# A change to a kernel

A Trainium2 kernel in raw Bass. Each change is traced through the code before it is run; then its result is given, and at the end why.

## The inputs

From the reference program:

~~~python
D_MODEL = 1024
BATCH = 1
SEQ = 256
DEPTH = 2
N_Q_HEADS = 8
N_KV_HEADS = 2
HEAD_DIM = 128
Q_GROUP = N_Q_HEADS // N_KV_HEADS
ATTN_WIDTH = N_Q_HEADS * HEAD_DIM
KV_WIDTH = N_KV_HEADS * HEAD_DIM
ROPE_AXIS_DIM = HEAD_DIM // 2
ROPE_THETA = 10000.0
GRID_W = 64
Q_BLOCK = 128
LRU_WIDTH = D_MODEL
LRU_BLOCKS = 8
LRU_BLOCK_W = LRU_WIDTH // LRU_BLOCKS
CONV_WIDTH = 4
CONV_PAD_LEFT = 2
CONV_PAD_RIGHT = 1
LRU_C = 8.0
N_BRANCHES = 2
IN_WIDTH = ATTN_WIDTH + 2 * KV_WIDTH + 2 * LRU_WIDTH + N_BRANCHES * D_MODEL
D_FF = 2816
N_EXPERTS = 8
TOP_K = 2
EXPERT_FF = 3584
N_DENSE = (DEPTH + 1) // 2
N_MOE = DEPTH // 2
N_MOD = 6
NORM_EPS = 1e-6
MEM_LEN = 256
MLA_HEADS = 6
MLA_NOPE = 64
MLA_ROPE = 32
MLA_V = 64
MLA_Q_RANK = 256
MLA_KV_RANK = 128
DIFF_HEADS = 6
DIFF_HD = 32
MOBA_HEADS = 4
MOBA_HD = 64
MOBA_BLOCK = 256
MOBA_TOPK = 3
MOBA_Q_CHUNK = 32
CROSS_HEADS = 4
CROSS_HD = D_MODEL // CROSS_HEADS
D_FF_2 = 4 * D_MODEL
EPS = 1e-6
NEG = -1e30
C_Q = MLA_Q_RANK
def setup_inputs(seed=0):
    out = dict(first_inputs(seed))
    for name, value in second_inputs(seed + 1).items():
        if name != "x":
            out[name + "_2"] = value
    return out
def setup_inputs(seed=0):
    import zlib
    import numpy as np
    out = dict(_drawn_inputs(seed))
    spreads = {}
    factors = {'q_norm_gain': 7.28,
     'k_norm_gain': 8.0,
     'lru_b_a': 8.0,
     'lru_b_x': 7.102,
     'router_b': 5.774,
     'attn_norm_2': 3.421,
     'mla_q_norm_2': 8.0,
     'mla_kv_norm_2': 8.0,
     'diff_lambda_q1_2': 3.888,
     'diff_lambda_k1_2': 8.0,
     'diff_sub_norm_2': 5.497,
     'cross_norm_2': 8.0,
     'mem_norm_2': 8.0,
     'final_norm_2': 2.878}
    for name, (base, spread) in spreads.items():
        noise = np.random.default_rng([zlib.crc32(name.encode()), seed]).standard_normal(out[name].shape)
        drawn = base * np.exp(spread * noise) if base else spread * noise
        out[name] = __import__('jax').numpy.asarray(drawn.astype(out[name].dtype))
    for name, factor in factors.items():
        out[name] = (out[name] * factor).astype(out[name].dtype)
    return out
~~~

## The kernel

This version passes the check below. Parts that the changes do not touch are left out, as marked.

~~~python
from contextlib import ExitStack
import math
import numpy as np
import concourse.bass as bass
from concourse import mybir
F32 = mybir.dt.float32
F32R = mybir.dt.float32r
I32 = mybir.dt.int32
ACT = mybir.ActivationFunctionType
ALU = mybir.AluOpType
X = mybir.AxisListType.X
P = 128
T = 256
TT = T // P
D = 1024
KD = D // P
# ... lines 17 to 27 left out
HALF_LINE = 16
# ... lines 29 to 44 left out
SLOT = 4096
# ... lines 46 to 104 left out
    (name, c), half = MIX_ITEMS[n // 2], n % 2
# ... lines 106 to 127 left out
    for p, (what, g, half) in enumerate(pieces):
# ... lines 129 to 140 left out
    cut = events.index(("piece", 3 * 2 * GROUPS - 5, "up", GROUPS - 1, 1)) + 1
# ... lines 142 to 301 left out
        for half in range(2):
# ... lines 303 to 413 left out
        self.first_half, self.slot, self.ready, self.before = [], [], [], []
# ... lines 415 to 448 left out
        for half in range(2):
# ... lines 450 to 457 left out
    grid_w, theta, half = 64, 10000.0, HD // 4
# ... lines 459 to 465 left out
    half = ROPE // 2
    f = np.float32
    return np.power(f(10000.0), -np.arange(half, dtype=f) / f(half)).astype(f).reshape(1, half)
def program(nc, I, out):
    plan, stream = Tiles(), Stream()
    with ExitStack() as ctx:
# ... lines 472 to 477 left out
        ring_mem = ctx.enter_context(nc.sbuf_tensor("ring", [P, RING_A, SLOT], F32))
        ring_end = nc.sbuf_base
        ctx.enter_context(nc.sbuf_tensor("half_line", [P, HALF_LINE], F32))
        arena_offset = nc.sbuf_base
        arena = ctx.enter_context(nc.sbuf_tensor("arena", [P, arena_cols], F32))
        def rounded(name, at, *shape):
            return nc.alloc_sbuf_tensor_at(name, [P, *shape], F32R, offset=arena_offset + 4 * at)
        ps = ctx.enter_context(nc.psum_tensor("ps", [P, 8, 512], F32))
        class Region:
            def __init__(self, start, size):
                self.pos, self.end = start, start + size
            def cut(self, *shape):
                n = int(np.prod(shape))
                v = arena[:, self.pos:self.pos + n]
                self.pos += n
                assert self.pos <= self.end, "the arena is full"
                if len(shape) == 1:
                    return v
                names = "abcd"[:len(shape)]
                return v.rearrange(f"p ({' '.join(names)}) -> p {' '.join(names)}",
                                   **dict(zip(names, shape)))
# ... lines 499 to 501 left out
        lru_at = everything.pos
        everything.cut(2 * SLOT + HALF_LINE)
# ... lines 504 to 524 left out
        lru = Region(lru_at, 2 * SLOT)
        rg, ig, ag, tg = (lru.cut(KD, T) for _ in range(4))
        xn = Region(lru_at, 2 * SLOT).cut(TT, D)
        rows = Region(lru_at + SLOT, SLOT).cut(6, P)
        PADDED = T + 3
        xrp = Region(lru_at + SLOT, SLOT).cut(KD, PADDED)
        late_slots = [arena[:, lru_at + i * SLOT:lru_at + (i + 1) * SLOT] for i in range(2)]
# ... lines 532 to 539 left out
        qT_at = one.pos
        qT = one.cut(HEADS, T)
        kT = one.cut(KV_HEADS, T)
        one.cut(HALF_LINE)
        sg_at = one.pos
        one.cut(2 * KD * T + HALF_LINE)
        pp_at = one.pos
        pp = one.cut(5, 512)
        one.cut(HALF_LINE)
# ... lines 549 to 554 left out
        rope_tmp = Region(qT_at, 2560).cut(3, 10 * 2 * 32)
        squares = Region(qT_at, 2560).cut(2, ATTN + KVW)
        h_fwd = Region(qk_at, 2560).cut(KD, T)
        gains1 = Region(pp_at + 2048 + HALF_LINE, 512).cut(2, HD)
        attnT = qT
        g_attn = Region(sg_at, 2048).cut(KD, T)
        g_lru = Region(qk_at, 2560).cut(KD, T)
        mix_hi = rounded("mix_hi", -SLOT - HALF_LINE, 2, 2048)
        mix_hi_early, mix_hi_late = rounded("mix_hi_early", sg_at, 2048), rounded("mix_hi_late", pp_at + HALF_LINE, 2048)
        hT_hi, hT_lo = rounded("hT_hi", sg_at + 2048 + HALF_LINE, KD, T), rounded("hT_lo", TT * D, KD, T)
        merged_hi, merged_lo = rounded("merged_hi", sg_at + 2048 + HALF_LINE, KD, T), rounded("merged_lo", TT * D, KD, T)
        attn_hi, attn_lo = rounded("attn_hi", lru_at + SLOT + KD * T, KD, T), rounded("attn_lo", qT_at, KD, T)
        lru_hi = rounded("lru_hi", lru_at + SLOT, KD, T)
        lru_lo = rounded("lru_lo", gx_at, KD, T)
        mod_row = Region(TT * D, KD * T).cut(4, 512)
        tmp1 = Region(free_at + 2048 + D, D).cut(2, 512)
        tmpT = Region(free_at + 2048, 2048).cut(2, 512)
        hid = Region(qk_at, 3072)
        silu_b, hg = hid.cut(4, T), hid.cut(4, T)
        expert = Region(free_at + 2048, free_size - 2048)
        hidden_split_moe = rounded("hidden_split_moe", free_at, 2, 512)
        xn_moe = expert.cut(TT, D)
        to_slots = Region(rope1_at, TT * P).cut(TT, P)
        to_tokens_at = expert.pos
        to_tokens = expert.cut(T)
        slot_index = expert.cut(P)
        y_at = expert.pos
        y_slots = expert.cut(D)
        weighted = Region(y_at, TT * P).cut(TT, P)
        y_hi_at = expert.pos
        expert.cut(512)
        route_at = expert.pos
        silu_moe, hidden_moe = expert.cut(512), expert.cut(512)
        hi_at = expert.pos
        expert.cut(HI_BUFFERS, 2048)
        y_hi, y_lo = rounded("y_hi", y_hi_at, 512), rounded("y_lo", y_at, 2, 512)
        last_y_hi = rounded("last_y_hi", route_at, 2, 512)
        to_tokens_hot = rounded("to_tokens_hot", to_tokens_at, T)
        slot_weight = sums[:, 0, 0:1]
        weights_hi = rounded("weights_hi", hi_at + HALF_LINE, HI_BUFFERS, 2048)
        ring_rest = nc.alloc_sbuf_tensor_at("ring_rest", [P, RING_A, SLOT], F32R,
                                            offset=ring_end - 4 * RING_A * SLOT)
        late_rest = rounded("late_rest", lru_at, 2, SLOT)
        xg_hi, xg_lo = rounded("xg_hi", TT * D, KD, P), rounded("xg_lo", TT * D + KD * P, KD, P)
        xg = Region(TT * D + KD * P, KD * P).cut(KD, P)
        before_me, all_ones = (Region(y_at + i * P, P).cut(P) for i in range(2))
        gain_row = Region(TT * D, D).cut(D)
        rpp = Region(route_at, 1024)
        rw = rpp.cut(KD, EXPERTS)
        rb = rpp.cut(EXPERTS)
        comb = Region(small_at, 22).cut(TT, TURNS)
        place = Region(small_at + 22, 24).cut(TT, TURNS + 1)
        rsm_at = Region(small_at + 46, 114)
        lg, eq, cum, w1, w2, top = (rsm_at.cut(TT, EXPERTS) for _ in range(6))
        gap = rsm_at.cut(EXPERTS)
        more = rsm_at.cut(EXTRA).bitcast(I32)
        expert_of = rsm_at.cut(EXTRA).bitcast(I32)
        l2, top2, chosen = (rpp.cut(TT, EXPERTS) for _ in range(3))
        ones8, n_tokens, crowded, nth_crowded = (rpp.cut(EXPERTS) for _ in range(4))
        picked = rpp.cut(EXTRA, EXPERTS)
        of_turn = rpp.cut(2 * TT + 1, EXTRA, EXPERTS)
        of_turn_sum = rpp.cut(2 * TT + 1, EXTRA)
        two = Region(free_at, free_size)
        mask = two.cut(TT, T)
        dist = two.cut(TT, T)
        rope2 = two.cut(2, TT, ROPE // 2)
        inv_freq = two.cut(ROPE // 2)
        pipe_at = two.pos
        pipe = two.cut(8, 512)
        scores2 = [pipe[:, i, :] for i in range(2)]
        probs2 = [pipe[:, 2 + i, :] for i in range(4)]
        probsT2 = [pipe[:, 6 + i, :] for i in range(2)]
        xn2 = Region(pipe_at, 4096).cut(TT, D)
        cross_at = two.pos
        cqn = two.cut(TT, A_END)
        qh = two.cut(TT, MLA_H, QKD)
        kvh = two.cut(TT, MLA_H, NOPE + MLA_V)
        ka = two.cut(TT, MLA_H, QKD)
        qaT = two.cut(MLA_H, T)
        kaT = two.cut(MLA_H, T)
        dqkT = two.cut(2 * DW // P, T)
        dv = two.cut(TT, DIFF_H, 2 * DIFF_HD)
        mqkT = two.cut(2 * MW // P, T)
        mv = two.cut(TT, MW)
        ob = two.cut(TT, DIFF_H, 2 * DIFF_HD)
        latent_junk = Region(pipe_at, 4096).cut(TT, DW)
        osq = Region(cross_at, TT * A_END).cut(TT, DIFF_H, 2 * DIFF_HD)
        oT = hT
        cqT = Region(pipe_at + 2048, 1024).cut(3, T)
        ropeA = Region(pipe_at, 2048).cut(4, MLA_H * ROPE // 2)
        ckr = Region(pipe_at + 1024, 64).cut(TT, ROPE)
        mem = Region(lru_at, 2 * SLOT)
        mem_nat, memT, ckT, cv = mem.cut(TT, D), mem.cut(KD, T), mem.cut(KD, T), mem.cut(TT, D)
        gained = Region(lru_at + TT * D, TT * D).cut(TT, D)
        gained_junk = Region(lru_at + 2 * TT * D, 2 * TT * D).cut(2 * TT, D)
        cqTT = Region(cross_at, 2048).cut(KD, T)
        tmp2 = Region(pipe_at, 1024).cut(2, 512)
# ... lines 652 to 669 stand in the diff
        posk, posq = setup2.cut(T), setup2.cut(TT)
        lams = setup2.cut(L, 4, DIFF_HD)
        ang = setup2.cut(6, TT, ROPE // 2)
        lprod = setup2.cut(2 * L, DIFF_HD)
        def mix_rounded(n):
            if n % HI_MIX < 2:
                return mix_hi[:, n % HI_MIX]
            return (mix_hi_early if n < MIX_AT["sg", 0] else mix_hi_late)[:, :]
        def place_mem(n, of):
            s, half = stream.slot[n], stream.first_half[n] % 2
            return of(s)[:, 2048 * half:2048 * half + 2048]
        def mix_piece(l, n):
            name, c = MIX_ITEMS[n // 2]
            at = stream.at[name, l, c, n % 2]
            cols = lambda v: v.rearrange("p (k n) -> p k n", k=KD // 2)
            return at, cols(place_mem(at, slot_mem)), cols(place_mem(at, rest_mem)), cols(mix_rounded(n))
        def piece_2(l, n):
            name, c, a, z = PIECES_2[n]
            at = stream.at[(name, l, c) if name in ("o2", "cq", "co") else (name, l)]
            width, buf = WIDTH_2.get(name, 512), buffer_2(n)
            hi = {"early": hi_early_2, "late": hi_late_2}[buf] if isinstance(buf, str) else mix_hi[:, buf]
            return at, *(of(stream.slot[at])[:, a * width:z * width] for of in (slot_mem, rest_mem)), \
                hi[:, 0:(z - a) * width]
        def last_in_buffer_2(l, n):
            same = [m for m in range(n) if buffer_2(m) == buffer_2(n)]
            if same:
                return done_key_2(l, same[-1])
            if buffer_2(n) == "late":
                return ("tro", l, 1)
            if l:
                return ("mlp", 0, FF2 // P // 2 - 1)
            return ("moe_down" if buffer_2(n) == "early" else "moe_up", TURNS - 1, GROUPS - 1)
        value = plan.value
        ready = [sem(f"slot{h // 2}_{h % 2}_landed") for h in range(2 * RING_B)]
        pe_done = sem("pe_done")
        emptied = {"act": sem("act_emptied"), "dve": sem("dve_emptied")}
        acc_emptied = sem("acc_emptied")
        def slot_mem(s):
            return ring_mem[:, s, :] if s < RING_A else late_slots[s - RING_A]
        def rest_mem(s):
            return ring_rest[:, s, :] if s < RING_A else late_rest[:, s - RING_A, :]
        def bank(key):
            return ps[:, 4 + plan.bank[key] % 4, :]
        def acc(t, c):
            return ps[:, 2 * t + c, :]
        def wait_emptied(eng, key):
            eng.wait_ge(emptied[plan.who[key]], plan.nth[key])
        def full(eng, key):
            eng.wait_ge(pe_done, value[key])
            return bank(key)
        def source(key):
            at = stream.at[key]
            mem = slot_mem(stream.slot[at])
            def part(w, a):
                mem, rows = place_mem(at, slot_mem), D // 2 * key[-1]
                return (mem.rearrange("p (k n) -> p k n", k=KD // 2),
                        w[rows:rows + D // 2].rearrange("(k p) n -> p k n", p=P)[:, :, a:a + 512])
            def cols(w, a, b):
                n = b - a
                k = w.shape[0] // P
                return (mem[:, 0:k * n].rearrange("p (k n) -> p k n", k=k),
                        w.rearrange("(k p) n -> p k n", p=P)[:, :, a:b])
            def deep(w, a, b):
                m = (b - a) // P
                return (mem[:, 0:m * D].rearrange("p (m n) -> p m n", m=m),
                        w[a:b].rearrange("(m p) n -> p m n", p=P))
            name, l = key[0], key[1]
            if name == "mod":
                a = key[2] * D + key[3] * 512
                return [part(I["w_mod"][l], a)]
            starts = {"qkv": 0, "xr": ATTN + 2 * KVW, "gx": ATTN + 2 * KVW + D,
                      "sg": ATTN + 2 * KVW + 2 * D}
            if name in starts:
                a = starts[name] + 512 * key[2]
                return [part(I["w_in"][l], a)]
            if name == "lru":
                n, mem = KD * P, place_mem(at, slot_mem)
                return [(mem[:, i * n:(i + 1) * n].rearrange("p (b j) -> p b j", b=KD),
                         w[l][key[2]].rearrange("b i j -> i b j"))
                        for i, w in enumerate((I["lru_w_a"], I["lru_w_x"]))]
            if name in ("ya", "yl", "wo"):
                w = I[{"ya": "w_o_attn", "yl": "w_o_lru", "wo": "w_out"}[name]][l]
                return [part(w, 512 * key[2])]
# ... lines 753 to 763 left out
                return [cols(I["w_in_2"][l], DQ + 512, DV)]
            if name == "dv":
                return [cols(I["w_in_2"][l], DV, MQ)]
            if name == "mqk":
                return [cols(I["w_in_2"][l], MQ, MV)]
            if name == "mv":
                return [cols(I["w_in_2"][l], MV, MV + MW)]
            if name == "u":
                nq, nk = MLA_H * QKD, MLA_H * (NOPE + MLA_V)
                return [(mem[:, 0:2 * nq].rearrange("p (k n) -> p k n", k=2),
                         I["mla_w_uq_2"][l].rearrange("(k p) n -> p k n", p=P)),
                        (mem[:, 2 * nq:2 * nq + nk], I["mla_w_ukv_2"][l])]
            if name in ("o2", "cq", "co"):
                w = I[{"o2": "w_out_2", "cq": "cross_wq_2", "co": "cross_wo_2"}[name]][l]
                return [cols(w, 512 * key[2], 512 * key[2] + 512)]
            if name in ("ck", "cv"):
                a = (D if name == "cv" else 0) + 512 * key[2]
                return [cols(I["cross_wkv_2"][l], a, a + 512)]
            if name == "w1":
                return [cols(I["mlp_w1_2"][l], 512 * key[2], 512 * key[2] + 512)]
            assert name == "w2", key
            return [deep(I["mlp_w2_2"][l], 512 * key[2], 512 * key[2] + 512)]
        def expert_source(what, e, g, mem):
            w = I[{"gate": "moe_w_gate", "up": "moe_w_up", "down": "moe_w_down"}[what]][0]
            one_e = w[bass.ds(e, 1)]
            if what == "down":
                return (mem.rearrange("p (m n) -> p m n", m=4),
                        one_e[:, 512 * g:512 * g + 512, :].rearrange("e (m p) n -> p (e m) n", p=P))
            return (mem.rearrange("p (k n) -> p k n", k=KD),
                    one_e[:, :, 512 * g:512 * g + 512].rearrange("e (k p) n -> p (e k) n", p=P))
        def extra_turns(eng):
            eng.wait_ge(sem("extra_turns_known"), 1)
            return eng.value_load(more[0:1, 0:1], min_val=0, max_val=EXTRA)
        def expert_of_turn(eng, e):
            return eng.value_load(expert_of[0:1, bass.ds(e - EXPERTS, 1)], min_val=0, max_val=EXPERTS - 1)
        def over_turns(eng, turn, skipped):
            with eng.Fori(1, EXPERTS) as e:
                turn(e)
            extra = extra_turns(eng)
            with eng.Fori(EXPERTS, TURNS) as e:
                with eng.If(extra - e > -EXPERTS):
                    turn(e)
                with eng.Else():
                    skipped(e)
        turn_steps = value["moe_gate", 1, 0] - value["moe_gate", 0, 0]
        turn_empties = {who: plan.nth[name, 1, 0] - plan.nth[name, 0, 0]
                        for who, name in (("act", "moe_gate"), ("dve", "moe_up"))}
        def nth_at(key_of, e, back=0):
            key = key_of(1)
            n = turn_empties[plan.who[key]]
            return (plan.nth[key] - (1 + back) * n) + e * n
        def step_at(key_of, e, back=0):
            return (value[key_of(1)] - (1 + back) * turn_steps) + e * turn_steps
        def of_turn_at(first, per_turn, e, back=0):
            return (first - back * per_turn) + e * per_turn
        moe_head, moe_tail = head_and_tail()
        moe_pieces = [at[1:] for kind, *at in moe_head + moe_tail if kind == "piece"]
        n_pieces = len(moe_pieces)
        per_slot = 3 * GROUPS // RING_B
        def piece_slot(p):
            what, g, half = moe_pieces[p]
            return stream.at["moe", what, 0, g]
        def piece_cols(mem, p):
            what, g, half = moe_pieces[p]
            return mem[:, half * 2048:(half + 1) * 2048]
        def piece_done(p, e):
            name, g = piece_key(*moe_pieces[p % n_pieces])
            return (value[name, 0, g] - (turn_steps if p < 0 else 0)) + e * turn_steps
        steps_mlp, steps_ffn = mlp_steps(), ffn_steps()
        def ffn_piece(n):
            kind, j = steps_ffn[n]
            if kind == "in":
                items = [("ffn_gate", j // 4), ("ffn_up", j // 4)]
                width = min(512, FF - 512 * (j // 4))
                halves = [slot_mem(stream.slot[stream.at[item]])[:, 0:KD * width]
                          .rearrange("p (k n) -> p k n", k=KD)[:, :, (j % 4) * P:(j % 4 + 1) * P] for item in items]
            else:
                items = [("ffn_down", j // 2)] * 2
                mem = slot_mem(stream.slot[stream.at[items[0]]])
                halves = [mem[:, (2 * (j % 2) + i) * D:(2 * (j % 2) + i + 1) * D]
# ... lines 844 to 850 stand in the diff
        def ffn_value(n):
            kind, j = steps_ffn[n]
            return value[("ffn" if kind == "in" else "ffn_out", j)]
        def piece(l, n):
            kind, j = steps_mlp[n]
            item = ("w1" if kind == "in" else "w2", l, j // 2)
            mem = slot_mem(stream.slot[stream.at[item]])
            if kind == "in":
                raw = mem.rearrange("p (k n) -> p k n", k=KD)[:, :, (j % 2) * 256:(j % 2 + 1) * 256]
                halves = [raw[:, 4 * i:4 * i + 4] for i in range(2)]
            else:
                halves = [mem[:, (2 * (j % 2) + i) * D:(2 * (j % 2) + i + 1) * D]
                          .rearrange("p (k n) -> p k n", k=4) for i in range(2)]
            return item, halves, len(steps_ffn) + len(steps_mlp) * l + n
        def piece_part(number, part, half, as_read):
            v = w_split[number % 2][:, part, half * 1024:(half + 1) * 1024]
            if as_read:
                v = v.bitcast(F32)
            return v.rearrange("p (k n) -> p k n", k=4)
        def piece_step(l, n):
            kind, j = steps_mlp[n]
            return value[("mlp" if kind == "in" else "mlp_down", l, j)]
        block = ctx.enter_context(nc.Block())
        @block.sync
        def _(sp):
            for t in range(TT):
                sp.dma_start(x[:, t], I["x"][0, t * P:(t + 1) * P, :]).then_inc(sem(f"x_landed_{t}"), 16)
            def load(n):
                if stream.items[n][0] == "hold":
                    return
                if stream.before[n]:
                    sp.wait_ge(pe_done, max(value[stream.last_read[b]] for b in stream.before[n]))
                for dst, src in source(stream.items[n]):
                    sp.dma_start(dst, src).then_inc(ready[stream.first_half[n]], 16)
            for n in range(stream.before_experts):
                load(n)
            per_turn = 3 * GROUPS
            slot_per_turn = 16 * per_turn // RING_B
            def load_turn(turn, expert, first):
                for i in range(per_turn):
                    n = stream.before_experts + i
                    s = stream.slot[n]
                    if not first:
                        before = stream.last_read[stream.before[n + per_turn][-1]]
                        sp.wait_ge(pe_done, (value[before] - turn_steps) + turn * turn_steps)
                    elif stream.before[n]:
                        sp.wait_ge(pe_done, max(value[stream.last_read[b]] for b in stream.before[n]))
                    else:
                        sp.wait_ge(sem("lru_dir_done"), 2 * L)
                        sp.wait_ge(sem("xn_ready"), 3 * 2 * L)
                    what, g = expert_slots()[i]
                    dst, src = expert_source(what, expert, g, slot_mem(s))
                    sp.dma_start(dst, src).then_inc(ready[2 * s], 16)
            def skip_turn(e):
                for n in range(stream.before_experts + per_turn - RING_B, stream.before_experts + per_turn):
                    s = stream.slot[n]
                    sp.wait_ge(ready[2 * s], (stream.ready[n] - slot_per_turn) + e * slot_per_turn)
                    sp.sem_inc(ready[2 * s], slot_per_turn)
            load_turn(0, 0, True)
            with sp.Fori(1, EXPERTS) as e:
                load_turn(e, e, False)
            extra = extra_turns(sp)
            with sp.Fori(EXPERTS, TURNS) as e:
                with sp.If(extra - e > -EXPERTS):
                    load_turn(e, expert_of_turn(sp, e), False)
                with sp.Else():
                    skip_turn(e)
            sp.wait_ge(pe_done, value["moe_up", TURNS - 1, GROUPS - 1])
            sp.dma_start(gain_row, I["final_gain"].rearrange("(o n) -> o n", o=1).partition_broadcast(P))\
                .then_inc(sem("final_gain_landed"), 16)
            for n in range(stream.before_experts + TURNS * per_turn, len(stream.items)):
                load(n)
            for t in range(TT):
                sp.wait_ge(sem("out_ready"), t + 1)
                sp.dma_start(out[0, t * P:(t + 1) * P, :], x[:, t]).then_inc(sem("out_stored"), 16)
            sp.wait_ge(sem("out_stored"), 16 * TT)
        @block.gpsimd
        def _(pool):
            chain = [0]
            def link(ins):
# ... lines 931 to 987 left out
        def _(pe):
# ... lines 989 to 1210 left out
            def memory_product(l, key, part, parts=2):
                if part == 0:
# ... lines 1213 to 1217 left out
                if key[0] == "ck":
                    mm = mm_T(b[:, part * T:(part + 1) * T], w, (2 * (key[2] % 2) + part) * P, memT)
                else:
                    t = key[3]
                    for k in range(part * KD // parts, (part + 1) * KD // parts):
                        mm = pe.matmul(b, memT[:, k, t * P:(t + 1) * P], w[:, k, :],
                                       start=(k == 0), stop=(k == KD - 1))
                if part == parts - 1:
                    done(mm)
            def attention(units, b, l, scores, values, out_T):
                n = len(units)
                probs, probsT = (probs1, probsT1) if b == 1 else (probs2, probsT2)
                for s in range(n + 3):
# ... lines 1231 to 1241 left out
                    if b == 2 and fill_at(s) is not None:
                        item, part, parts = fill_at(s)
                        memory_product(l, memory_steps(l)[item], part, parts)
# ... lines 1245 to 1292 left out
            first_modulation(1)
            first_modulation(2)
            pe.wait_ge(sem("rows_landed"), 16 * L * 14)
            for i, n in enumerate((V1N, V1N, BMN, BMN, V2N)):
                mm = pe.transpose(ps[:, 0, 96 * i + 16:96 * i + 16 + n], rows[0:n, i, :], ident[0:n, 0:n])
            done(mm)
            first_modulation(3)
            for l in range(L):
                if l:
                    keep_busy(open_bank(("tr1", l, 0)), 8)
                    turn("tr1", l, xn, "xn_ready", 3 * 2 * l)
                    pe.wait_ge(acc_emptied, acc_uses[0])
                    keep_busy(acc(0, 0), 14)
                h_split = (hT_hi, hT_lo)
                def lru_gates(d):
                    w = half_weights(("lru", l, d)).rearrange("p (g b j) -> p g b j", g=2, b=KD)
                    for b in range(KD):
                        if d == 0:
                            pe.wait_ge(sem("xc_ready"), KD * l + b + 1)
                        o = open_bank(("lru", l, d, b))
                        for g in range(2):
                            mm = pe.matmul(o[:, g * T:(g + 1) * T], w[:, g, b, :], xc[:, b, :],
                                           start=True, stop=True)
                        done(mm)
                for c in range(3):
                    mix_nat(l, c, h_split)
                    modulation(l, c)
                for c in range(2):
                    mix_T("xr", l, c, h_split)
                    modulation(l, 3 + c)
                mix_T("gx", l, 0, h_split)
                modulation(l, 5)
                lru_gates(0)
                pe.wait_ge(sem("roped"), l + 1)
                for j in range(5):
                    b = open_bank(("trq", l, j))
                    for i in range(2):
                        for t in range(TT):
                            h = 2 * j + i
                            mm = pe.transpose(b[:, i * T + t * P:i * T + (t + 1) * P],
                                              qk[:, t, h * HD:(h + 1) * HD], ident)
                    done(mm)
                wait_emptied(pe, ("trq", l, 4))
                attention([("gqa", h) for h in range(HEADS)], 1, l,
                          lambda u, half: [(qT[:, u[1], :], kT[:, u[1] // GROUP, :])],
                          lambda u, kt, i: v1[:, kt, (u[1] // GROUP) * HD:(u[1] // GROUP + 1) * HD],
                          lambda u: [(0, P, 0)])
                mix_T("gx", l, 1, h_split)
                modulation(l, 6)
                mix_T("sg", l, 0, h_split)
                modulation(l, 7)
                lru_gates(1)
                mix_T("sg", l, 1, h_split)
                modulation(l, 8)
                mix_T("sg", l, 2, h_split)
                mix_T("sg", l, 3, h_split)
                modulation(l, 9)
                pe.wait_ge(sem("attn_split_ready"), l + 1)
                for c in range(2):
                    mix_T("ya", l, c, (attn_hi, attn_lo))
                    modulation(l, 10 + c)
                pe.wait_ge(sem("lru_split_ready"), l + 1)
                for c in range(2):
                    mix_T("yl", l, c, (lru_hi, lru_lo))
                modulation(l, 12)
                mix_out(l, (merged_hi, merged_lo))
                keep_busy(open_bank(("tr2", l, 0)), 8)
                turn("tr2", l, xn if l == 0 else xn_moe, "xn_ready", 3 * (2 * l + 1))
                pe.wait_ge(acc_emptied, acc_uses[0])
                keep_busy(acc(0, 0), 3 if l else 12)
                hT_ready("tr2", l)
                def down(w, act, m, first, last):
                    for t in range(TT):
                        for c in range(2):
                            mm = pe.matmul(acc(t, c), act[:, t * P:(t + 1) * P], w[:, m, c * 512:(c + 1) * 512],
                                           start=first, stop=last)
                    return mm
                if l == 0:
                    for n, (kind, j) in enumerate(steps_ffn):
                        pe.wait_ge(sem("rest_ready"), 2 * n + 2)
# ... lines 1373 to 1379 stand in the diff
                                        pe.wait_ge(sem("ffn_hT_split_ready"), k // 2 + 1)
                                    for q, (sw, sx) in enumerate(parts):
                                        mm = pe.matmul(b[:, g * T:(g + 1) * T], w[:, sw, g, k, :],
                                                       (hT_hi_ffn, hT_lo)[sx][:, k, :], start=(k == 0 and q == 0),
                                                       stop=(k == KD - 1 and q == 2))
                        else:
# ... lines 1386 to 1392 stand in the diff
                                                 w[:, sw, m, c * 512:(c + 1) * 512],
                                                 start=(j == 0 and m == 0 and q == 0),
                                                 stop=(j == FT // 2 - 1 and m == 1 and q == 2))
                            if j < FT // 2 - 1:
                                for m in range(2):
                                    for t in range(TT):
                                        for q in range(3):
                                            for c in range(2):
                                                mm = out_part(t, c, m, q)
                            else:
                                for t, c in BY_TILE:
                                    for m in range(2):
                                        for q in range(3):
                                            mm = out_part(t, c, m, q)
                                    if (t, c) != BY_TILE[-1]:
                                        done(mm)
                        done(mm)
                    acc_uses[0] += 1
            pe.wait_ge(sem("router_landed"), 32)
            b = open_bank(("rt",))
            for t in range(TT):
                for k in range(KD):
                    mm = pe.matmul(b[:, t * EXPERTS:(t + 1) * EXPERTS], hT[:, k, t * P:(t + 1) * P], rw[:, k, :],
                                   start=(k == 0), stop=(k == KD - 1))
            done(mm)
            keep_busy(acc(0, 0), 9)
            pe.wait_ge(sem("route_constants"), 3)
            pe.wait_ge(sem("chosen_ready"), 1)
            b = open_bank(("pos",))
            pe.matmul(b[:, 0:EXPERTS], before_me, chosen[:, 0], start=True, stop=True)
            pe.matmul(b[:, EXPERTS:2 * EXPERTS], before_me, chosen[:, 1], start=True, stop=False)
            pe.matmul(b[:, EXPERTS:2 * EXPERTS], all_ones, chosen[:, 0], start=False, stop=True)
            pe.matmul(b[:, 2 * EXPERTS:3 * EXPERTS], all_ones, chosen[:, 0], start=True, stop=False)
            done(pe.matmul(b[:, 2 * EXPERTS:3 * EXPERTS], all_ones, chosen[:, 1], start=False, stop=True))
            base_acc = acc_uses[0]
            def open_at(key_of, e):
                before = plan.rotation[plan.bank[key_of(1)] - 4]
                who = plan.who[before]
                pe.wait_ge(emptied[who], (plan.nth[before] - turn_empties[who]) + e * turn_empties[who])
                return bank(key_of(1))
            def scatter(b, t, c, y_part):
                hot = to_tokens_hot[:, t * P:(t + 1) * P]
                pe.matmul(b, hot, y_part, start=True, stop=False)
                done(pe.matmul(b, hot, y_lo[:, c], start=False, stop=True))
            def gather(open_tile):
                for half in range(2):
                    b = open_tile(half)
                    for i in range(4):
                        k = 4 * half + i
                        for t in range(TT):
                            mm = pe.matmul(b[:, i * P:(i + 1) * P], xn_moe[:, t, k * P:(k + 1) * P],
                                           to_slots[:, t], start=(t == 0), stop=(t == 1))
                    done(mm)
            def expert_part(events, e, back=0):
                def project(b, p, g):
                    pe.wait_ge(sem("moe_rest_ready"), (p + 1) + e * n_pieces)
                    if p < 2:
                        pe.wait_ge(sem("xg_split_ready"), (p + 1) + e * 2)
                    hi = weights_hi[:, p % HI_BUFFERS].rearrange("p (k n) -> p k n", k=KD // 2)
                    lo = piece_cols(rest_mem(stream.slot[piece_slot(p)]), p).rearrange("p (k n) -> p k n", k=KD // 2)
                    half = moe_pieces[p][2]
                    for i in range(KD // 2):
                        k = half * KD // 2 + i
                        pe.matmul(b, xg_hi[:, k, :], hi[:, i, :], start=(k == 0), stop=False)
                        pe.matmul(b, xg_hi[:, k, :], lo[:, i, :], start=False, stop=False)
                        mm = pe.matmul(b, xg_lo[:, k, :], hi[:, i, :], start=False, stop=(k == KD - 1))
                    done(mm)
                def down(p, g):
                    half = moe_pieces[p][2]
                    pe.wait_ge(sem("moe_rest_ready"), of_turn_at(p + 1, n_pieces, e, back))
                    if g == 0 and half == 0:
                        pe.wait_ge(acc_emptied, base_acc + 1 + e)
                    if g < GROUPS - 1:
                        if half == 0:
                            pe.wait_ge(sem("hidden_moe_ready"), of_turn_at(g + 1, GROUPS + 1, e, back))
                    else:
                        pe.wait_ge(sem("hidden_moe_ready"), of_turn_at(g + 1 + half, GROUPS + 1, e, back))
                    hi = weights_hi[:, p % HI_BUFFERS].rearrange("p (m n) -> p m n", m=2)
                    lo = piece_cols(rest_mem(stream.slot[piece_slot(p)]), p).rearrange("p (m n) -> p m n", m=2)
                    for m in range(2):
# ... lines 1473 to 1537 left out
            for l in range(L):
# ... lines 1539 to 1585 left out
                for part in range(2):
                    memory_product(l, memory_steps(l)[0], part)
# ... lines 1588 to 1650 left out
                for n, (kind, j) in enumerate(steps_mlp):
                    number = len(steps_ffn) + len(steps_mlp) * l + n
                    pe.wait_ge(sem("rest_ready"), 2 * number + 2)
                    parts = [(0, 0), (0, 1), (1, 0)]
                    if kind == "in":
                        b = open_bank(("mlp", l, j))
                        w = w_split[number % 2].rearrange("p s (k n) -> p s k n", k=KD)
# ... lines 1658 to 1665 left out
                    else:
                        pe.wait_ge(sem("hidden_split_ready"), n2 * l + j + 1)
                        w = w_split[number % 2].rearrange("p s (m n) -> p s m n", m=2)
                        def out_part(t, c, m, q):
                            sw, sx = parts[q]
                            return pe.matmul(acc(t, c), hidden_split[:, sx, j % 4, m * T + t * P:m * T + (t + 1) * P],
# ... lines 1672 to 1690 left out
        def _(act):
# ... lines 1692 to 1707 left out
            def deviation(src, junk, order, ready):
                f(st[:, 10:11], eps, ACT.Sqrt)
                begun = set()
                for i, (t, c) in enumerate(order):
                    ready(i)
                    link(squares_of(t, c, src, junk))
                    part = st[:, 2 * t + c:2 * t + c + 1]
                    if t not in begun:
                        begun.add(t)
                        chain[0] += 1
                        f(st[:, 4 + t:5 + t], part, ACT.Identity, scale=1.0 / D, bias=eps)\
                            .then_inc(sem("act_chain"), 1)
                    else:
                        act.wait_ge(sem("act_chain"), chain[0])
                        f(st[:, 6 + t:7 + t], part, ACT.Sqrt, scale=1.0 / D, bias=st[:, 4 + t:5 + t])\
# ... lines 1723 to 1842 left out
            for l in range(L):
# ... lines 1844 to 2013 left out
                def round_hidden(j):
# ... lines 2015 to 2017 left out
                    f(hidden_split_ffn[:, 0, j % 4], hg[:, j % 4], ACT.Copy).then_inc(sem("ffn_hidden_rounded"), 1)
# ... lines 2019 to 2024 left out
                else:
# ... lines 2026 to 2037 left out
                    for n, (kind, j) in enumerate(steps_ffn):
                        if n + 2 < len(steps_ffn):
# ... lines 2040 to 2157 left out
            for l in range(L):
# ... lines 2159 to 2263 left out
                def round_hidden(j):
# ... lines 2265 to 2267 left out
                    f(hidden_split[:, 0, j % 4], squared[:, j % 2], ACT.Copy)\
# ... lines 2269 to 2274 left out
                for n, (kind, j) in enumerate(steps_mlp):
                    if n + 2 < len(steps_mlp):
                        round_weights(n + 2)
                    if kind == "in":
# ... lines 2279 to 2281 left out
                        empty(f(relu_b[:, j % 4], b, ACT.Relu), ("mlp", l, j))
# ... lines 2283 to 2288 left out
        def _(dve):
# ... lines 2290 to 2502 left out
            for l in range(L):
# ... lines 2504 to 2674 left out
                def rest_of_hidden(j):
                    dve.wait_ge(sem("ffn_hidden_rounded"), j + 1)
                    tt(hidden_split_ffn[:, 1, j % 4], hg[:, j % 4], hidden_split_ffn[:, 0, j % 4].bitcast(F32),
# ... lines 2678 to 2685 left out
                else:
# ... lines 2687 to 2700 left out
                    for n, (kind, j) in enumerate(steps_ffn):
                        if n + 2 < len(steps_ffn):
# ... lines 2703 to 2947 left out
            for l in range(L):
# ... lines 2949 to 3043 left out
                def rest_of_hidden(j):
                    dve.wait_ge(sem("hidden_rounded"), n2 * l + j + 1)
                    tt(hidden_split[:, 1, j % 4], squared[:, j % 2], hidden_split[:, 0, j % 4].bitcast(F32),
# ... lines 3047 to 3053 left out
                for n, (kind, j) in enumerate(steps_mlp):
                    if n + 2 < len(steps_mlp):
                        rest_of_weights(n + 2)
                    if kind == "in":
# ... lines 3058 to 3060 left out
                        tt(squared[:, j % 2], relu_b[:, j % 4], relu_b[:, j % 4], ALU.mult)\
# ... lines 3062 to 3098 left out
~~~

## The check

Each version is built for the chip and then run in the instruction-level simulator with its race detector on. The run must end, and the outputs must be finite and agree with the reference within bounds. A version can fail by a data race, a semaphore race, a deadlock, NaN or inf, wrong values, a read of memory that it has not written, or a refusal by the build. The simulator fills memory that was never written with NaN and refuses most reads of bytes that still belong to an earlier tile. The race detector takes semaphore waits and drains, with what follows from them, as order. Queue order serves between TensorE's matmuls and transposes, except in the row-tile case below; on another engine it does not order a compute instruction's write after an earlier compute instruction's read, whatever the distance. It also counts as data races, when nothing orders them, two engines on one PSUM bank and 32-partition quadrant, reads included; two matmuls from different row tiles of one tiling mode into one bank and quadrant; and two Pool instructions in which different Q7 cores both read or both write the same 16 partitions, the cores being counted from each operand's start partition. A wait on an engine's compute instruction covers its earlier compute instructions. Most reads of SBUF or PSUM bytes last written under another tensor's name are refused, padding included.

## Change 1, to the kernel above

~~~diff
--- before.py
+++ after.py
@@ -652,18 +652,16 @@
         relu_b = Region(lru_at + 3 * TT * D, 2048).cut(4, 512)
         squared = Region(cross_at + 12288 + 3 * HALF_LINE, 1024).cut(2, 512)
         assert cross_at + 13312 + 3 * HALF_LINE <= arena_cols
-        w_split = [rounded("w_split_0", lru_at + TT * D, 2, 2048), rounded("w_split_1", cross_at, 2, 2048)]
+        w_split = [rounded("w_split_0", lru_at + TT * D + HALF_LINE, 2, 2048), rounded("w_split_1", cross_at, 2, 2048)]
         hT_split = rounded("hT_split", cross_at + 4096 + HALF_LINE, 2, KD, T)
         turned_hi = rounded("turned_hi", lru_at + 3 * TT * D, KD, T)
         hi_early_2 = rounded("hi_early_2", lru_at + 2 * TT * D, 2048)
         oT_hi = rounded("oT_hi", cross_at + 7744 + HALF_LINE, KD, T)
         hi_late_2 = rounded("hi_late_2", cross_at + 10240, 2048)
-        hidden_split = rounded("hidden_split", cross_at + 8192 + 2 * HALF_LINE, 2, 4, 512)
-        w_split_ffn = {"in": [rounded("w_in_ffn_0", lru_at + SLOT + HALF_LINE, 2, 2048), rounded("w_in_ffn_1", sg_at, 2, 2048)],
-                       "out": [rounded("w_out_ffn_0", lru_at + SLOT, 2, 2048),
-                               rounded("w_out_ffn_1", sg_at + HALF_LINE, 2, 2048)]}
+        hidden_split = rounded("hidden_split", cross_at + 8192 + 3 * HALF_LINE, 2, 4, 512)
+        w_split_ffn = [rounded("w_split_ffn_0", lru_at + SLOT + HALF_LINE, 2, 2048), rounded("w_split_ffn_1", sg_at, 2, 2048)]
         hT_hi_ffn = rounded("hT_hi_ffn", lru_at + TT * D, KD, T)
-        hidden_split_ffn = rounded("hidden_split_ffn", qT_at + HALF_LINE, 2, 4, T)
+        hidden_split_ffn = rounded("hidden_split_ffn", qT_at, 2, 4, T)
         setup2 = Region(pipe_at + 2816, 1280)
         posk_i, posq_i = setup2.cut(T).bitcast(I32), setup2.cut(TT).bitcast(I32)
         gain_row2 = Region(pipe_at + 2048, D).cut(D)
@@ -844,7 +842,7 @@
                           .rearrange("p (k n) -> p k n", k=KD) for i in range(2)]
             return items, halves
         def ffn_piece_part(n, part, half, as_read):
-            v = w_split_ffn[steps_ffn[n][0]][n % 2][:, part, half * 1024:(half + 1) * 1024]
+            v = w_split_ffn[n % 2][:, part, half * 1024:(half + 1) * 1024]
             if as_read:
                 v = v.bitcast(F32)
             return v.rearrange("p (k n) -> p k n", k=KD)
@@ -1373,7 +1371,7 @@
                         parts = [(0, 0), (0, 1), (1, 0)]
                         if kind == "in":
                             b = open_bank(("ffn", j))
-                            w = w_split_ffn["in"][n % 2].rearrange("p s (g k n) -> p s g k n", g=2, k=KD)
+                            w = w_split_ffn[n % 2].rearrange("p s (g k n) -> p s g k n", g=2, k=KD)
                             for g in range(2):
                                 for k in range(KD):
                                     if n == g == 0 and k % 2 == 0:
@@ -1386,7 +1384,7 @@
                             if j == 0:
                                 pe.wait_ge(acc_emptied, acc_uses[0])
                             pe.wait_ge(sem("ffn_hidden_split_ready"), 2 * j + 2)
-                            w = w_split_ffn["out"][n % 2].rearrange("p s (m n) -> p s m n", m=2)
+                            w = w_split_ffn[n % 2].rearrange("p s (m n) -> p s m n", m=2)
                             def out_part(t, c, m, q):
                                 sw, sx = parts[q]
                                 return pe.matmul(acc(t, c), hidden_split_ffn[:, sx, (2 * j + m) % 4, t * P:(t + 1) * P],
~~~

### Trace

1. The diff, hunk by hunk.
 - `w_split[0]` ("w_split_0") moves from `lru_at + TT * D` to `lru_at + TT * D + HALF_LINE`; `w_split[1]` stays at `cross_at`.
 - `hidden_split` moves from `cross_at + 8192 + 2 * HALF_LINE` to `+ 3 * HALF_LINE`.
 - The four ffn weight buffers become two, `w_split_ffn_0` at `lru_at + SLOT + HALF_LINE` and `w_split_ffn_1` at `sg_at`, used by both "in" and "out" steps.
 - `hidden_split_ffn` moves from `qT_at + HALF_LINE` to `qT_at`.
 - `ffn_piece_part` and the two PE views of the ffn weights drop the kind index.
 No semaphore, wait, bank or instruction is added or removed.

2. Ffn buffers, sizes. Does `w_split_ffn_0` fit? It is 2 x 2048 = 4096 columns from `lru_at` + 4096 + 16 = 4112, so it ends at 8208. `everything.cut(2 * SLOT + HALF_LINE)` reserves 8192 + 16 = 8208, so it ends exactly on the reservation. `w_split_ffn_1` covers `sg_at` + 0 to 4096; `one.cut(2 * KD * T + HALF_LINE)` gives 4112. `hT_hi_ffn` covers `lru_at` + 2048 to 4096, below 4112. These fit.

3. Ffn buffers, names and turnover. With one name per parity, "in" and "out" pieces share bytes and name. Step n uses buffer n % 2, and the writer goes through `ffn_piece_part`, which now picks the same `w_split_ffn[n % 2]` as PE. The views are `p s (g k n)` with 2 x 8 x 128 = 2048 and `p s (m n)` with 2 x 1024 = 2048, so both shapes match. Before, the out buffer of a parity already overlapped the in buffer of that parity in all but 16 columns, so step n's bytes had to be free before step n+2 was written whichever kind came next. The writers' waits are in left-out lines. The two halves of a part are 1024 columns in the same order for both kinds. Nothing printed breaks here.

4. `hidden_split_ffn`. Size 2 x 4 x 256 = 2048, now `qT_at` to `qT_at` + 2048, exactly the extent of `qT` (8 x 256). Before, it ran 16 columns into `kT`. `attn_lo` lies on the same bytes under another name, and it is read by PE in the "ya" steps, before "yl", `mix_out` and the ffn. Writers are `f(hidden_split_ffn[:, 0, j % 4], ...)` and `tt(hidden_split_ffn[:, 1, j % 4], ...)`, and each follows an ffn product that PE issues after those reads. PE reads it after `ffn_hidden_split_ready` reaches 2j + 2. The bytes are written under that name first.

5. `hidden_split`. Size 2 x 4 x 512 = 4096 from `cross_at` + 8240, ending at 12336. `squared` begins at 12288 + 48 = 12336, so they abut. `hT_split` ends at 4112 + 4096 = 8208, below 8240. No overlap there.

6. `w_split_0`. Size 2 x 2048 = 4096 columns, from `lru_at` + 2048 + 16 = 2064 to 6160. The unchanged line `relu_b = Region(lru_at + 3 * TT * D, 2048).cut(4, 512)` begins at 3 x 2048 = 6144. Do they share bytes? Columns 6144 to 6160 belong to both: the last 16 columns of `w_split_0`'s part 1 and `relu_b[:, 0, 0:16]`. In the version before, 2048 + 4096 = 6144 and the two abutted. Are those 16 columns used? `piece_part` takes `half * 1024:(half + 1) * 1024`, so half 1 ends at 2048 and includes them. In `"p s (k n) -> p s k n", k=KD` they are k = 7, n = 240 to 255 of the low part, multiplied by the `(1, 0)` entry of `parts`. For an "out" piece they are m = 1, n = 1008 to 1023. Both uses are live.

7. Which steps meet? The number is `len(steps_ffn) + len(steps_mlp) * l + n`. From D_FF = 2816 there are 22 "in" steps and, by `FT // 2 - 1`, 11 "out" steps, so 33, if `ffn_steps()` holds each once (its body is left out). `steps_mlp` is 16 + 16 = 32 likewise. Then n = 0 has number 33 and uses `w_split_1`; n = 1 has 34 and uses `w_split_0`.
 - Trip n = 0, taken as kind "in" with j = 0: ACT writes `f(relu_b[:, j % 4], b, ACT.Relu)` into `relu_b[:, 0]` after PE finishes step 0. Loops issue `round_weights(n + 2)` and `rest_of_weights(n + 2)`, so pieces 0 and 1 are prepared ahead; piece 1 sits in `w_split_0`.
 - PE starts step 1 upon `rest_ready` at 2 x 34 + 2 = 70 and reads the low part's k = 7.

8. Is ACT's write of `relu_b[:, 0]` ordered against PE's read in step 1? ACT needs PE's step 0 result only; PE's printed step 1 wait is on `rest_ready`, produced by preparing weights, with no wait on that Relu. A bank wait for step 1 concerns an older bank user. So ACT's write and PE's read of columns 6144 to 6160 run concurrently. If the parity were the other way, the collision would be with piece 2, written by DVE once step 0 is done, beside the same Relu. Either parity collides.

9. A middle trip: j = 4, 8 and 12 again write `relu_b[:, 0]` while `w_split_0` is filled or read for a step one or two later. The steps for l = 1 repeat this. DVE's read for `squared[:, 0]` also meets these 16 columns, which a later low-part write may replace.

10. Other consequences. When PE reads the 16 columns after the Relu wrote them through `arena`, the read is of bytes last written under another name, which would be refused; otherwise the product takes relu values as weights. These depend on which access lands first, whereas the missing order holds on every schedule. The Trainium skill's overview names unsynced concurrent access to one memory as a real hazard between engines, since engines synchronise only through semaphores.

11. Weighing. The ffn hunks and `hidden_split` close by their sums. The `w_split_0` move overlaps `relu_b` by 16 live columns with ACT, DVE and PE accesses that no printed wait orders. The first fault expected is a data race in the MLP of layer 0; the foreign-name read ranks second, wrong values third. The forecast is failure by data race.

Verdict before the run: it fails with a data race (chance of passing: 4 in 100).

### Result

The version failed with a data race.

~~~text
RaceCondition: Single-core race (core 0)
READ(w_split_0_70) without proper synchronization with prior op WRITE(arena) which is Activation instruction #1379, but this READ is only synchronized with Activation instructions through #1376.
Prior Instruction I-16347 : ACT Activation wait:S[pe_done]>=1050 out=[dt.float32@arena_set+10240:[[32700, 128], [1, 512]]] in=[dt.float32@ps_set+3072:[[4096, 128], [1, 512]], 0, 1, 0] func=ActivationFunctionType.Relu  update:S[act_emptied]++1
Current Instruction I-10155 :  PE Matmult out=[dt.float32@ps_set+3840:[[4096, 128], [1, 256]]] in=[dt.float32r@hT_split_72_set+1792:[[4096, 128], [1, 256]], dt.float32r@w_split_0_70_set+3968:[[4096, 128], [1, 128]]] start_tensor_calc=False stop_tensor_calc=True tile_size=(128, 128) tile_position=(0, 0)  update:S[pe_done]++1
~~~

## Trying a fix

Steps 6 to 8 found this: the Relu write at `arena` column 10240 is `relu_b[:, 0]`, and PE's `w_split_0` read at 3968 is the low part's k = 7. A repair must make both disjoint; starting `relu_b` `HALF_LINE` later keeps the moved weights.

~~~diff
--- before.py
+++ after.py
@@ -650,5 +650,5 @@
         cqTT = Region(cross_at, 2048).cut(KD, T)
         tmp2 = Region(pipe_at, 1024).cut(2, 512)
-        relu_b = Region(lru_at + 3 * TT * D, 2048).cut(4, 512)
+        relu_b = Region(lru_at + 3 * TT * D + HALF_LINE, 2048).cut(4, 512)
         squared = Region(cross_at + 12288 + 3 * HALF_LINE, 1024).cut(2, 512)
         assert cross_at + 13312 + 3 * HALF_LINE <= arena_cols
~~~

`relu_b` now starts at column 6160, where `w_split_0` ends, and ends at 8208, exactly the reservation `2 * SLOT + HALF_LINE`. Its last 16 columns meet only `w_split_ffn_0`, whose PE reads precede the MLP products. The moved weights still reach 16 columns into `cv` and `turned_hi`; the waits there are left out, though the run passed the first fill of those bytes. A hidden fault in layer 1 is the main risk, and a modest one. Chance of passing: 85 in 100.

The patched version passed the check.

The pass confirms that ending the overlap is enough: no wait was added, so the patch cures the fault and adds no order. It gives up nothing of the change. The meetings with `cv` and `turned_hi` drew no report, but their waits are left out. The other hunks passed only together, and not on a chip. Disjoint bytes were not the only possible repair, as the try has it: the check would also take waits that order every access to the shared columns. Moving `w_split_0` back to `lru_at + TT * D` would end this overlap too, but it would undo that hunk.

## Why change 1 failed

The race detector takes semaphore waits and drains as order between ACT and PE, and no such wait joins this Relu to this matmul. Before the change the two buffers abutted 6144 columns past `lru_at`, so disjoint bytes were the protection. On a chip the Relu can overwrite prepared weights before PE reads them; the Trainium skill's overview calls such unsynced access a real hazard.

The trace in hindsight. Steps 6 to 8 decide the case and hold: the sums, the live low-part columns and the unordered Relu and matmul.

Step 7's order in `mlp_steps()` and step 8's bank wait rest on left-out lines; the result settles the doubt over PE waiting on the Relu, which it does not. Step 8's race with DVE's write and its other parity were not shown by the run. The message names a Relu into `relu_b[:, 0]`, and its matmul reads `hT_split`, as only an "in" step does; the only "in" step of a layer that uses `w_split_0` is n = 1, and layer 0 comes first, so this is step 7's trip and not one of step 9's.

Step 10's read under another name was not reached either. The patched version leaves `w_split_0` and `relu_b` no shared columns, so it cannot arise between them there.

To carry over. When a buffer is shifted by padding inside a shared arena, recompute its end against every unchanged neighbour placed by its own absolute offset; buffers that exactly abutted may now overlap by the padding, and a write to the shared bytes then races with any other access to them that nothing orders.
